# A change to a kernel

A Trainium2 kernel in Tile for eight cores. Each change is traced through the code before it is run; then its result is given, and at the end why.

## The inputs

From the reference program:

~~~python
D_MODEL = 1024
BATCH = 1
SEQ = 1024
DEPTH = 1
BRANCH_WIDTH = D_MODEL // 2
HEAD_DIM = 64
N_BRANCH = 4
CONV_WIDTH_A = BRANCH_WIDTH
CONV_K = 3
NSA_HEADS = BRANCH_WIDTH // HEAD_DIM
NSA_KV_GROUPS = 2
NSA_REP = NSA_HEADS // NSA_KV_GROUPS
NSA_WIDTH = NSA_HEADS * HEAD_DIM
KV_WIDTH = NSA_KV_GROUPS * HEAD_DIM
CMP_BLOCK = 32
CMP_STRIDE = 16
SLC_BLOCK = 64
SLC_TOPN = 16
WIN = 512
Q_BLOCK = 128
NEG = -1e30
FORCE = 1e6
POOL_WINDOWS = (2, 4, 8, 16)
POOL_GROUPS = len(POOL_WINDOWS)
POOL_GROUP_DIM = BRANCH_WIDTH // POOL_GROUPS
POOL_WIDTH = BRANCH_WIDTH
SGU_CHUNK = 128
SGU_GROUPS = 4
SGU_WIDTH = BRANCH_WIDTH
SGU_GROUP_DIM = SGU_WIDTH // SGU_GROUPS
D_FF = 2816
FF_CONV_K = 3
RMS_EPS = 1e-6
IN_SPLITS = (CONV_WIDTH_A, CONV_WIDTH_A, CONV_WIDTH_A, NSA_WIDTH, 6 * KV_WIDTH, 3 * NSA_HEADS,
             POOL_WIDTH, 2 * SGU_WIDTH, N_BRANCH * D_MODEL)
N_IN = sum(IN_SPLITS)
kernel_name = 'hybrid_gated_parallel_mixer'
_drawn_inputs = setup_float32
def setup_float32(seed: int = 0) -> dict:
    key = jax.random.key(0)
    k = jax.random.split(key, 20)
    f32 = jnp.float32
    nrm = lambda kk, shape: jax.random.normal(kk, shape, f32)
    L = DEPTH
    return {
        'x': nrm(k[0], (BATCH, SEQ, D_MODEL)),
        'norm1_g': 1.0 + 0.1 * nrm(k[1], (L, D_MODEL)),
        'w_in': nrm(k[2], (L, D_MODEL, N_IN)) * D_MODEL ** -0.5,
        'conv_a_w': nrm(k[3], (L, CONV_K, CONV_WIDTH_A)) * CONV_K ** -0.5,
        'qk_norm_g': 1.0 + 0.1 * nrm(k[4], (L, 4, HEAD_DIM)),
        'cmp_pe': 0.5 * nrm(k[5], (L, 2, CMP_BLOCK, HEAD_DIM)),
        'cmp_w1': nrm(k[6], (L, 2, CMP_BLOCK * HEAD_DIM, HEAD_DIM)) * (CMP_BLOCK * HEAD_DIM) ** -0.5,
        'cmp_w2': nrm(k[7], (L, 2, HEAD_DIM, HEAD_DIM)) * HEAD_DIM ** -0.5,
        'pool_w': nrm(k[8], (L, POOL_GROUPS, POOL_GROUP_DIM, POOL_GROUP_DIM)) * POOL_GROUP_DIM ** -0.5,
        'pool_scale': 1.0 + 0.1 * nrm(k[9], (L, POOL_WIDTH)),
        'sgu_norm_g': 1.0 + 0.1 * nrm(k[10], (L, SGU_WIDTH)),
        'sgu_w': nrm(k[11], (L, SGU_GROUPS, SGU_CHUNK, SGU_CHUNK)) * SGU_CHUNK ** -0.5,
        'sgu_b': 1.0 + 0.1 * nrm(k[12], (L, SGU_GROUPS, SGU_CHUNK)),
        'w_branch': nrm(k[13], (L, N_BRANCH, BRANCH_WIDTH, D_MODEL)) * BRANCH_WIDTH ** -0.5,
        'w_o': nrm(k[14], (L, D_MODEL, D_MODEL)) * D_MODEL ** -0.5,
        'norm2_g': 1.0 + 0.1 * nrm(k[15], (L, D_MODEL)),
        'w_up': nrm(k[16], (L, D_MODEL, 2 * D_FF)) * D_MODEL ** -0.5,
        'conv_ff_w': nrm(k[17], (L, FF_CONV_K, D_FF)) * FF_CONV_K ** -0.5,
        'w_down': nrm(k[18], (L, D_FF, D_MODEL)) * D_FF ** -0.5,
    }
def setup_float32(seed=0):
    import zlib
    import numpy as np
    out = dict(_drawn_inputs(seed))
    spreads = {}
    factors = {'qk_norm_g': 8.0, 'sgu_norm_g': 2.76}
    for name, (base, spread) in spreads.items():
        noise = np.random.default_rng([zlib.crc32(name.encode()), seed]).standard_normal(out[name].shape)
        drawn = base * np.exp(spread * noise) if base else spread * noise
        out[name] = __import__('jax').numpy.asarray(drawn.astype(out[name].dtype))
    for name, factor in factors.items():
        out[name] = (out[name] * factor).astype(out[name].dtype)
    return out
def setup_inputs():
    return {k: jnp.asarray(v).astype(jnp.bfloat16) for k, v in setup_float32(0).items()}
~~~

## The kernel

This version passes the check below. Parts that the changes do not touch are left out, as marked.

~~~python
import ml_dtypes
import numpy as np
from contextlib import ExitStack
from concourse import bass, mybir
from concourse.libnrt import PhysicalAddress, get_dma_mask_from_physical, logical_to_physical_core_id
F32 = mybir.dt.float32
BF = mybir.dt.bfloat16
ACT = mybir.ActivationFunctionType
OP = mybir.AluOpType
AX = mybir.AxisListType
GROUPS = [list(range(8))]
NEG = -1e30
def input_shard_spec():
    c = ("core_a", "core_b", "hbm")
    return {"conv_ff_w": (None, None, c), "conv_a_w": (None, None, c)}
def _consts():
    p = np.arange(128)[:, None]
    f = np.arange(128)[None, :]
    ident = (p == f).astype(np.float32)
    mu = np.where(f > p, NEG, 0.0)
    mut = np.where(p > f, NEG, 0.0)
    me = np.where(f <= p, NEG, 0.0)
    met = np.where(p <= f, NEG, 0.0)
    tril = (p <= f).astype(np.float32)
    t = np.arange(1024)
    n = np.arange(128)
    val = (16 * n[:, None] + 31 <= t[None, :]) & (n[:, None] < 63)
    mct = np.where(val, 0.0, NEG)
    mc = mct[:64].T.reshape(8, 128, 64).transpose(1, 0, 2).reshape(128, 512)
    main = np.concatenate([mu, mut, me, met, tril, mc, mct], axis=1)
    krows = np.zeros((3, 8, 3, 128), np.float32)
    krows[0, :, 1, :] = 1
    krows[1, :, 2, :] = 1
    aux = np.zeros((8, 128, 28), np.float32)
    aux[:, :, 0:8] = (t >= 31).astype(np.float32).reshape(8, 128).T[None]
    for c in range(8):
        w = 2 << (c // 2)
        aux[c, :, 8:11] = [w >= 4, w >= 8, w >= 16]
        aux[c, :, 11] = 1.0 / w
        aux[c, :, 12:28] = 1.0 / np.minimum(np.arange(16) + 1.0, w)
    return ident, main, krows.reshape(3, 3072), aux
def kernel(tc, ins, outs):
    nc = tc.nc
    out = outs[0]
    V, S, PE, PL = nc.vector, nc.scalar, nc.tensor, nc.gpsimd
    bf = lambda a: a.astype(ml_dtypes.bfloat16)
    ident_np, main_np, krows_np, aux_np = _consts()
    d_ident = nc.inline_tensor(bf(ident_np), name="c_ident")
    d_main = nc.inline_tensor(bf(main_np), name="c_main")
    d_krows = nc.inline_tensor(bf(krows_np), name="c_krows")
    d_kc = nc.inline_tensor(bf(np.repeat(np.array([[0.], [0.], [1.]]), 128, 1)), name="c_kc")
    d_aux = nc.inline_tensor(aux_np.reshape(1024, 28), name="c_aux")
    pid = nc.sync.partition_id()
# ... lines 54 to 61 left out
    def dma(o, i, eng=None, chain=0, after=None):
        ins_ = (eng or nc.sync).dma_start(out=o, in_=i)
        if after is not None:
            tc.add_manual_dep(ins_.ins, after.ins.name, dep, reason="behind the exchange")
        if chain:
            if len(wq) >= chain:
                tc.add_manual_dep(ins_.ins, wq[-chain].ins.name, dep, reason="throttle")
            wq.append(ins_)
        return ins_
    CH = 3
    with ExitStack() as es:
        cst = es.enter_context(tc.sbuf_pool(name="cst", bufs=1))
        wp = es.enter_context(tc.sbuf_pool(name="wp", bufs=14))
        p1 = ExitStack()
        wk = p1.enter_context(tc.sbuf_pool(name="wk", bufs=1))
        wk2 = p1.enter_context(tc.sbuf_pool(name="wk2", bufs=2))
        ps1 = ExitStack()
        pp = ps1.enter_context(tc.psum_pool(name="pp", bufs=1))
        def mmt(nm="mm"):
            return pp.tile([128, 512], F32, name=nm, tag="mm", bufs=6)
        def tpt(nm="tp"):
            return pp.tile([128, 1024], BF, name=nm, tag="tp", bufs=1)
        xt = cst.tile([128, 1024], BF, name="xt")
        ident = cst.tile([128, 128], BF, name="ident")
        prg = cst.tile([8, 128], BF, name="prg")
        g1t = cst.tile([128, 8], F32, name="g1t")
        dma(prg[:], ins["norm1_g"][0].rearrange("(k p) -> k p", p=128), eng=nc.scalar)
        dma(ident[:], d_ident[:, :], eng=nc.scalar)
        dma(xt[:], x2d[bass.ds(pid * 128, 128), :])
        prow = cst.tile([64, 128], BF, name="prow")
        V.memset(prow[:], 0.0)
        prf = cst.tile([128, 64], F32, name="prf")
        mhalf = cst.tile([128, 8], F32, name="mhalf")
        scr = cst.tile([128, 12], F32, name="scr")
        def mark():
            with tc.issue_after(cc1.last_trigger.ins):
                gn[0] += 1
                return PL.memset(scr[:, gn[0]:gn[0] + 1], 0.0)
        PL.memset(mhalf[:], -0.5)
        def whalf(nm):
            return wp.tile([128, 2048], BF, name=nm, tag="W")
        def wcols(nm, c0, n, ch=CH, after=None):
            r = []
            for u in range(2):
                v_ = whalf("%s_%d" % (nm, u))[:, 0:4 * n].rearrange("p (k n) -> p k n", k=4)
                dma(v_, w_in[512 * u:512 * u + 512, bass.ds(c0, n) if not isinstance(c0, int) else slice(c0, c0 + n)].rearrange("(k p) n -> p k n", p=128), chain=ch, after=after)
                r += [v_[:, k, :] for k in range(4)]
            return r
        w_kva = wcols("w_kva", 2048, 512, 0)
        w_kvb = wcols("w_kvb", 2560, 280, 0)
        wac = cst.tile([128, 8, 5, 64], BF, name="wac")
        def load_wac(i, **kw):
            c0 = (512, 1024, 0, 2840)[i]
            return dma(wac[:, :, i, :], w_in[:, bass.ds((pidp if i > 1 else pid) * 64 + c0, 64)].rearrange("(k p) n -> p k n", p=128), **kw)
        load_wac(0)
        load_wac(1)
        cmain = cst.tile([128, 5 * 128 + 512 + 1024], BF, name="cmain")
        MU, MUT, ME, MET, TRIL = [cmain[:, i * 128:(i + 1) * 128] for i in range(5)]
        MC = cmain[:, 640:1152].rearrange("p (i n) -> p i n", i=8)
        MCT = cmain[:, 1152:2176]
        aux = cst.tile([128, 28], F32, name="aux")
        anyv = aux[:, 0:8]
        R1 = cst.tile([128, 8, 262], BF, name="R1")
        R2 = cst.tile([128, 8, 384], BF, name="R2")
        H = cst.tile([128, 8, 8, 128], BF, name="H")
        TG = cst.tile([128, 8, 4, 128], BF, name="TG")
        ACr = cst.tile([128, 8, 128], BF, name="ACr")
        OB = cst.tile([128, 8, 64], BF, name="OB")
        KC = cst.tile([128, 128], BF, name="KC")
        RX = R1[0:2, :, 0:128]
        ARs = [R2[:, :, 128 * a:128 * a + 128] for a in range(3)]
        cc1 = es.enter_context(tc.collective(
            replica_groups=GROUPS, shared_outs=[R1[:], R2[:], H[:], TG[:], ACr[:], OB[:]], sems=18))
        V.memset(R2[64:128, :, :], 0.0)
        V.memset(KC[:], 0.0)
        def xchg(cc, i, dst, src, acq, **kw):
            inc = cc.remote_dma_broadcast_einops(dst, src, remote_sem=cc.sems[i], **kw)
            cc.wait_inc(cc.sems[i], inc, acquire=acq)
        A2A = dict(rearrange="R p S f -> S p R f")
        AG = dict(repeat="R p f -> S p R f")
        w1bd = wk.tile([128, 32, 128], BF, name="w1bd", tag="Pm0")
        V.memset(w1bd[0:64, :, 64:128], 0.0)
        PL.memset(w1bd[64:128, :, 0:64], 0.0)
        pe_n = cst.tile([32, 2, 64], BF, name="pe_n")
        w2t = cst.tile([128, 128], BF, name="w2t")
        V.memset(w2t[:], 0.0)
        order = [0, 2, 3, 1]
        ident2 = cst.tile([128, 128], BF, name="ident2")
        V.tensor_scalar(out=ident2[:], in0=ident[:], scalar1=2.0, scalar2=None, op0=OP.mult)
        tp = tpt()
        PE.transpose(tp[:, 0:8], prg[:], ident[0:8, 0:8])
        V.tensor_copy(g1t[:], tp[:, 0:8])
        g1 = g1t[:].unsqueeze(2)
        st = cst.tile([128, 2], F32, name="st")
        rst = cst.tile([128, 1], F32, name="rst")
        junk = wk.tile([128, 1024], BF, name="junk", tag="t2")
        S.activation(junk[:], xt[:], ACT.Square, accum_out=st[:, 0:1])
        V.tensor_scalar(out=st[:, 1:2], in0=st[:, 0:1], scalar1=1.0 / 1024, scalar2=1e-6, op0=OP.mult, op1=OP.add)
        r0pow = PL.tensor_tensor(out=rst[:], in0=st[:, 1:2], in1=mhalf[:, 0:1], op=OP.pow)
        hn = wk.tile([128, 1024], BF, name="hn", tag="t1")
        V.tensor_scalar(out=hn[:], in0=xt[:], scalar1=rst[:], scalar2=None, op0=OP.mult)
        hT = cst.tile([128, 8, 128], BF, name="hT")
        tph = pp.tile([128, 1024], BF, name="tph", tag="o", bufs=1)
        tph2 = tpt("tph2")
        for k in range(8):
            PE.transpose((tph if k < 4 else tph2)[:, k % 4 * 128:(k % 4 + 1) * 128], hn[:, k * 128:(k + 1) * 128], ident[:])
        V.tensor_tensor(out=hT[:, 0:4], in0=tph[:, 0:512].rearrange("p (k s) -> p k s", k=4),
                        in1=g1[:, 0:4].to_broadcast([128, 4, 128]), op=OP.mult)
        for k in range(4, 8):
            S.activation(hT[:, k, :], tph2[:, (k - 4) * 128:(k - 3) * 128], ACT.Copy, scale=g1t[:, k:k + 1])
        for u, sem in ((0, 2), (1, 17)):
            xchg(cc1, sem, H[:, :, 4 * u:4 * u + 4, :].rearrange("p r k s -> p r (k s)"),
# ... lines 174 to 179 left out
        with tc.issue_after(hsent.ins):
            wdup = PL.tensor_copy(wac[:, :, 4, :], wac[:, :, 2, :])
        hM = [hT[:, k, :] for k in range(8)]
        w_q = wcols("w_q", 1536, 512, 0, after=hsent)
        with tc.issue_after(r0pow.ins):
            for r0, src in ((8, ins["norm2_g"][0].rearrange("(k p) -> k p", p=128)),
                            (16, ins["sgu_norm_g"][0].rearrange("(k p) -> k p", p=128)),
                            (20, ins["pool_scale"][0].rearrange("(k p) -> k p", p=128))):
                dma(prow[r0:r0 + src.shape[0], :], src, eng=nc.gpsimd)
            dma(prow[32:36, 0:64], ins["qk_norm_g"][0], eng=nc.gpsimd)
            for u in range(2):
                dma(prow[36:39, 64 * u:64 * u + 64], ins["conv_a_w"][0], eng=nc.gpsimd)
        kva, kvb = mmt("kva"), mmt("kvb")
        for k in range(8):
            PE.matmul(kva[:], hM[k], w_kva[k], start=k == 0, stop=k == 7)
        cvn = wk.tile([128, 2, 2, 64], BF, name="cvn")
# ... lines 196 to 198 left out
        B1 = wk.tile([128, 8, 262], BF, name="B1", tag="B1")
        B2 = wk.tile([64, 8, 384], BF, name="B2", tag="B2")
        with tc.issue_after(r0pow.ins):
            PL.memset(B1[:, :, 192:193], 1.0)
            PL.memset(B1[:, :, 257:258], 1.0)
            PL.memset(B1[:, :, 261:262], 0.0)
        tpc = pp.tile([128, 1024], BF, name="tpc", tag="o", bufs=1)
        for g in range(2):
            kv_end = PE.transpose(tpc[:, g * 128:(g + 1) * 128], cvn[:, g].rearrange("p i d -> p (i d)"), ident[:])
        V.tensor_copy(B1[:, 0:4, 0:128], tpc[:, 0:128].unsqueeze(1).to_broadcast([128, 4, 128]))
        V.tensor_copy(B1[:, 4:8, 0:128], tpc[:, 128:256].unsqueeze(1).to_broadcast([128, 4, 128]))
        for g in range(2):
            S.copy(B1[:, 4 * g:4 * g + 4, 128:192], kva[:, 384 + 64 * g:448 + 64 * g].unsqueeze(1).to_broadcast([128, 4, 64]))
        ge = wk.tile([128, 24], F32, name="ge")
        S.activation(ge[:], kvb[:, 256:280], ACT.Exp, scale=-1.0)
        V.tensor_scalar(out=ge[:], in0=ge[:], scalar1=1.0, scalar2=None, op0=OP.add)
        V.reciprocal(ge[:], ge[:])
        V.tensor_copy(B1[:, :, 258:261], ge[:].rearrange("p (h c) -> p h c", h=8))
        V.tensor_copy(B1[:, 0:4, 193:257], kvb[:, 128:192].unsqueeze(1).to_broadcast([128, 4, 64]))
        S.copy(B1[:, 4:8, 193:257], kvb[:, 192:256].unsqueeze(1).to_broadcast([128, 4, 64]))
        xchg(cc1, 0, R1[:], B1[:], [R1[:]], **A2A)
        a2a1 = mark()
        wm = wcols("wm", pid * 512 + 4376, 512, 0, after=a2a1)
        dma(cmain[:, 0:640], d_main[:, 0:640], after=a2a1)
        dma(aux[:], d_aux[bass.ds(pid * 128, 128), :], after=a2a1)
        dma(R2[64:67, :, :], d_krows[:, :].rearrange("a (r f) -> a r f", r=8), after=a2a1)
        dma(KC[64:67, :], d_kc[:, :])
        dma(pe_n[:], ins["cmp_pe"][0].rearrange("j l d -> l j d"))
        for j in range(2):
            dma(w2t[64 * j:64 * j + 64, 64 * j:64 * j + 64], ins["cmp_w2"][0, j])
        w1c = whalf("w1c")[:].rearrange("p (l f) -> p l f", l=32)
        for j in range(2):
            dma(w1c[64 * j:64 * j + 64], ins["cmp_w1"][0, j].rearrange("(l d) f -> d l f", d=64), chain=CH, after=a2a1)
        dma(cmain[:, 640:2176], d_main[:, 640:2176], chain=CH, after=a2a1)
        wsv = wcols("wsv", 3864, 512, after=a2a1)
        sq = wk.tile([128, 12, 64], F32, name="sq")
        rq = cst.tile([128, 12], F32, name="rq")
        S.activation(sq[:, 8:10, :], kva[:, 256:384].rearrange("p (g d) -> p g d", g=2), ACT.Square)
        S.activation(sq[:, 10:12, :], kvb[:, 0:128].rearrange("p (g d) -> p g d", g=2), ACT.Square)
        rsq_ts, rsq_pw = [None], [None]
        def rsq(a, b):
            V.tensor_reduce(out=rq[:, a:b], in_=sq[:, a:b, :], axis=AX.X, op=OP.add)
            rsq_ts[0] = V.tensor_scalar(out=rq[:, a:b], in0=rq[:, a:b], scalar1=1.0 / 64, scalar2=1e-6, op0=OP.mult, op1=OP.add)
            with tc.issue_after(wdup.ins):
              with tc.issue_after(cc1.last_trigger.ins):
                rsq_pw[0] = PL.tensor_tensor(out=rq[:, a:b], in0=rq[:, a:b], in1=mhalf[:, 0:b - a], op=OP.pow)
        qn = wk.tile([128, 8, 64], BF, name="qn")
        kn = wk.tile([128, 4, 64], BF, name="kn")
        rsq(8, 12)
        V.tensor_tensor(out=kn[:, 0:2, :], in0=kva[:, 256:384].rearrange("p (g d) -> p g d", g=2),
                        in1=rq[:, 8:10].unsqueeze(2).to_broadcast([128, 2, 64]), op=OP.mult)
        V.tensor_tensor(out=kn[:, 2:4, :], in0=kvb[:, 0:128].rearrange("p (g d) -> p g d", g=2),
                        in1=rq[:, 10:12].unsqueeze(2).to_broadcast([128, 2, 64]), op=OP.mult)
        def q_part():
# ... lines 253 to 262 left out
            tpq = pp.tile([128, 1024], BF, name="tpq", tag="o", bufs=1)
            for h in range(8):
                PE.transpose(tpq[0:64, h * 128:(h + 1) * 128], qn[:, h, :], ident[:])
            with tc.high_priority():
                S.activation(B2[:, 0:4, 0:128], tpq[0:64, 0:512].rearrange("p (h s) -> p h s", h=4), ACT.Copy, scale=prf[0:64, 32:33])
                V.tensor_scalar(out=B2[:, 4:8, 0:128], in0=tpq[0:64, 512:1024].rearrange("p (h s) -> p h s", h=4),
                                scalar1=prf[0:64, 32:33], scalar2=None, op0=OP.mult)
            xchg(cc1, 1, R2[0:64], B2[:], [R2[0:64]], **A2A)
            yield
        ACs = wk.tile([128, 8, 128], BF, name="ACs")
        ub = wk.tile([128, 514], F32, name="ub")
        pl = wk.tile([128, 528], F32, name="pl")
        ab = wk.tile([128, 512], F32, name="ab")
        lo, hi = slice(0, 64), slice(64, 128)
        ac_last, gate_last = [kv_end], [None]
        def br_ac():
# ... lines 279 to 282 left out
            def bp(kh):
                for hb in range(2):
                    with tc.issue_after(ac_last[0].ins):
                        for k in range(4 * kh, 4 * kh + 4):
                            m_ = PE.matmul(pbp[hb][:], wac[:, k, 2 + hb:4 + hb, :], H[:, 4 * hb:4 * hb + 4, k, :], start=k == 0, stop=k == 7)
                    ac_last[0] = m_
# ... lines 289 to 297 left out
            for hb in range(2):
                p_ca = pca[hb]
                me_, ot = (lo, hi) if hb == 0 else (hi, lo)
                ac = wk.tile([128, 512], F32, name="ac")
                S.copy(ac[me_], p_ca[ot])
# ... lines 303 to 305 left out
            for hb in range(2):
                p_bp = pbp[hb]
                me_, ot = (lo, hi) if hb == 0 else (hi, lo)
                if hb == 0:
                    bp(1)
# ... lines 311 to 315 left out
        def mix(a_, b_, na=1, nb=1):
            for n_, _ in enumerate(a_):
                if n_ % na == na - 1:
                    for _i in range(nb):
                        next(b_, None)
        def br_ac_vec():
            t1 = wk.tile([128, 528], F32, name="t1", tag="t1")
            t2 = wk.tile([128, 528], F32, name="t2", tag="t2")
            with tc.issue_after(rsq_pw[0].ins):
                PL.tensor_add(t1[:, 1:528], pl[:, 1:528], pl[:, 0:527])
            y = wk.tile([128, 512], F32, name="ya")
            S.activation(y[:], ub[:, 0:512], ACT.Copy, scale=prf[:, 36:37])
            with tc.issue_after(rsq_ts[0].ins):
                V.scalar_tensor_tensor(out=y[:], in0=ub[:, 1:513], scalar=prf[:, 37:38], in1=y[:], op0=OP.mult, op1=OP.add)
            V.scalar_tensor_tensor(out=y[:], in0=ub[:, 2:514], scalar=prf[:, 38:39], in1=y[:], op0=OP.mult, op1=OP.add)
            yield
            for u, r_ in ((0, lo), (1, hi)):
                V.tensor_tensor(out=ACs[0:64, 4 * u:4 * u + 4, :].rearrange("p r s -> p (r s)"), in0=ab[r_], in1=y[r_], op=OP.mult)
            for a_, b_, s_, c_ in ((t2, t1, 2, 8), (t1, t2, 4, 9), (t2, t1, 8, 10)):
                n0 = 2 * s_ - 1
                V.scalar_tensor_tensor(out=a_[:, n0:528], in0=b_[:, n0 - s_:528 - s_], scalar=aux[:, c_:c_ + 1],
                                       in1=b_[:, n0:528], op0=OP.mult, op1=OP.add)
            yield
            sc_ = wk.tile([128, 16], F32, name="sc_")
# ... lines 340 to 346 left out
        def gates(i):
            TS = wk.tile([128, 8, 2, 128], BF, name="TS%d" % i, tag="B%d" % (i + 1))
            for b in range(2):
                for hb in range(2):
                    ps = mmt("pg")
                    for k in range(8):
                        gate_last[0] = PE.matmul(ps[:], wm[k][:, (2 * i + b) * 128:(2 * i + b + 1) * 128], H[:, 4 * hb:4 * hb + 4, k, :], start=k == 0, stop=k == 7)
                        if k % 4 == 3:
                            yield
                    S.activation(TS[:, 4 * hb:4 * hb + 4, b, :], ps[:].rearrange("p (r s) -> p r s", r=4), ACT.Tanh, scale=0.5)
            xchg(cc1, 4 + i, TG[:, :, 2 * i:2 * i + 2, :].rearrange("p r b s -> p r (b s)"), TS[:].rearrange("p r b s -> p r (b s)"), [TG[:, :, 2 * i:2 * i + 2, :]], **A2A)
            yield
        def chain_(*gs):
            for g in gs:
                yield from g
        def alt(a_, b_):
            gs = [a_, b_]
            while gs:
                for g in list(gs):
                    try:
                        yield next(g)
                    except StopIteration:
                        gs.remove(g)
# ... lines 370 to 373 left out
        with tc.issue_after(ac_last[0].ins):
            PE.transpose(tp[:, 0:64], prow[:], ident[0:64, 0:64])
        V.tensor_copy(prf[:], tp[:, 0:64])
        V.tensor_scalar(out=prf[0:64, 32:33], in0=prf[0:64, 32:33], scalar1=0.125, scalar2=None, op0=OP.mult)
        V.tensor_scalar(out=prf[:, 8:16], in0=prf[:, 8:16], scalar1=0.5, scalar2=None, op0=OP.mult)
        tpk = pp.tile([128, 1024], BF, name="tpk", tag="o", bufs=1)
        with tc.issue_after(ac_last[0].ins):
            for i in range(4):
                PE.transpose(tpk[0:64, i * 128:(i + 1) * 128], kn[:, i, :], ident[:])
        for i in range(4):
            ty, g = i // 2, i % 2
# ... lines 385 to 396 left out
        poolw = cst.tile([128, 8, 128], BF, name="poolw")
        swn = cst.tile([128, 4, 128], BF, name="swn")
        bB = cst.tile([128, 4, 128], BF, name="bB")
        wsu = wcols("wsu", 3352, 512, after=a2a2)
        dma(swn[:], ins["sgu_w"][0].rearrange("g t s -> t g s"), after=a2a2)
        dma(bB[:].rearrange("p g t -> p (g t)"), ins["sgu_b"][0].rearrange("g t -> (g t)").unsqueeze(0).to_broadcast([128, 512]), after=a2a2)
        dma(poolw[64:128], ins["pool_w"][0].rearrange("g (u c) d -> c (g u) d", u=2), after=a2a2)
        hid = wk.tile([128, 64], BF, name="hid")
        def cmp_head():
            V.tensor_copy(w1bd[0:64, :, 0:64], w1c[0:64])
            V.tensor_copy(w1bd[64:128, :, 64:128], w1c[64:128])
            peT = cst.tile([128, 32], BF, name="peT")
            tpp = tpt("tpp")
            with tc.issue_after(ac_last[0].ins):
                PE.transpose(tpp[:, 0:32], pe_n[:].rearrange("l j d -> l (j d)"), ident[0:32, 0:32])
            S.copy(peT[:], tpp[:, 0:32])
            yield
# ... lines 414 to 416 left out
            peb = cst.tile([128, 2], F32, name="peb")
# ... lines 418 to 420 left out
            CT = wk.tile([128, 1024], BF, name="CT", tag="t1")
# ... lines 422 to 426 left out
            ct = wk.tile([128, 64], F32, name="ct")
            th = wk.tile([128, 64], F32, name="th")
            S.activation(th[:, 0:63], hc[:, 0:63], ACT.Tanh, scale=0.5, bias=peb[:, 1:2])
            V.tensor_scalar(out=ct[:, 0:63], in0=hc[:, 0:63], scalar1=peb[:, 0:1], scalar2=0.5, op0=OP.add, op1=OP.mult)
            V.scalar_tensor_tensor(out=hid[:, 0:63], in0=th[:, 0:63], scalar=1.0, in1=ct[:, 0:63], op0=OP.add, op1=OP.mult)
            yield
            yield
        VC = wk.tile([128, 65], BF, name="VC")
        kcs = wk.tile([64, 64], F32, name="kcs")
        rk = cst.tile([64, 2], F32, name="rk")
        kcn = wk.tile([64, 64], BF, name="kcn")
        with tc.issue_after(r0pow.ins):
            PL.memset(VC[:], 0.0)
            PL.memset(VC[:, 64:65], 1.0)
        def cmp_tail():
            kvc = mmt("kvc")
            next(g_, None)
            with tc.issue_after(gate_last[0].ins):
              PE.matmul(kvc[0:63, 0:128], hid[:, 0:63], w2t[:], start=True, stop=True)
            V.tensor_copy(VC[0:63, 0:64], kvc[0:63, 64:128])
            S.activation(kcs[0:63, :], kvc[0:63, 0:64], ACT.Square, accum_out=rk[0:63, 0:1])
            V.tensor_scalar(out=rk[0:63, 1:2], in0=rk[0:63, 0:1], scalar1=1.0 / 64, scalar2=1e-6, op0=OP.mult, op1=OP.add)
            PL.tensor_tensor(out=rk[0:63, 0:1], in0=rk[0:63, 1:2], in1=mhalf[0:63, 0:1], op=OP.pow)
            V.tensor_scalar(out=kcn[0:63, :], in0=kvc[0:63, 0:64], scalar1=rk[0:63, 0:1], scalar2=None, op0=OP.mult)
            yield
            yield
            tpkc = tpt("tpkc")
            next(g_, None)
            with tc.issue_after(gate_last[0].ins):
              PE.transpose(tpkc[0:64, 0:63], kcn[0:63, :], ident[0:63, 0:63])
            V.tensor_scalar(out=KC[0:64, 0:63], in0=tpkc[0:64, 0:63], scalar1=prf[0:64, 33:34], scalar2=None, op0=OP.mult)
            yield
        OS = wk.tile([128, 8, 64], BF, name="OS")
        def qT(i):
            return R2[:, i, 0:128]
        def smax_chunk(i, typ, j0, j1, dst):
            ps = mmt("smx")
            n = (j1 - j0) * 128
            masks = []
            if j1 - 1 == i:
                masks.append((MU, (i - j0) * 128))
            if typ == 1 and j0 == i - 4:
                masks.append((ME, 0))
            PE.matmul(ps[:, 0:n], qT(i), R2[:, j0:j1, 128 + 128 * typ:256 + 128 * typ],
                      start=True, stop=not masks)
            for a, (m, o) in enumerate(masks):
                PE.matmul(ps[:, o:o + 128], ident[:], m, start=False, stop=a == len(masks) - 1)
            V.tensor_reduce(out=dst, in_=ps[:, 0:n], axis=AX.X, op=OP.max)
        pms = [None, None]
        NMXs = [None, None]
        def att_max(hb):
            pms[hb] = pm = wk2.tile([128, 4, 3, 2], F32, name="pm")
            NMXs[hb] = NMX = wk2.tile([128, 4, 67], BF, name="NMX")
            with tc.issue_after(r0pow.ins):
                PL.memset(NMX[:, :, 0:64], 0.0)
            for qi in range(4):
                i = 4 * hb + qi
                for typ in range(2):
                    lo = 0 if typ == 0 else max(0, i - 4)
                    if hb == 0:
                        smax_chunk(i, typ, lo, i + 1, pm[:, qi, typ, 0:1])
                    else:
                        mid = 4 if typ == 0 else lo + 3
                        smax_chunk(i, typ, lo, mid, pm[:, qi, typ, 0:1])
                        smax_chunk(i, typ, mid, i + 1, pm[:, qi, typ, 1:2])
                    yield
        def att_neg(hb):
# ... lines 494 to 496 left out
            for qi in range(4):
                i = 4 * hb + qi
                PE.matmul(psc[:, qi * 64:(qi + 1) * 64], qT(i), KC[:, 0:64], start=True, stop=False)
                PE.matmul(psc[:, qi * 64:(qi + 1) * 64], ident[:], MC[:, i, :], start=False, stop=True)
            with tc.high_priority():
              V.tensor_reduce(out=NMX[:, :, 66:67], in_=psc[:, 0:256].rearrange("p (q n) -> p q n", q=4),
                            axis=AX.X, op=OP.max, negate=True)
              V.tensor_reduce(out=NMX[:, :, 64:66], in_=pm[:, :, 0:2, 0:nch], axis=AX.X, op=OP.max, negate=True)
            yield
            pn = mmt("pn")
            for qi in range(4):
              with tc.issue_after(gate_last[0].ins):
                PE.matmul(pn[0:67, qi * 128:(qi + 1) * 128], NMX[:, qi, :], ident[:], start=True, stop=True)
            with tc.high_priority():
              (S.copy if hb == 0 else V.tensor_copy)(R2[64:67, 4 * hb:4 * hb + 4, 0:128], pn[64:67, :].rearrange("p (q s) -> p q s", q=4))
            yield
        Pms = [None, None]
        Pcs = [None, None]
        def att_exp(hb):
            Pms[hb] = Pm = wk.tile([128, 2, 4 * hb + 4, 512], BF, name="Pm%d" % hb, tag="Pm%d" % hb)
            Pcs[hb] = Pc = wk2.tile([128, 512], BF, name="Pc")
            ps = mmt("sTc")
            PE.matmul(ps[:], KC[:], R2[:, 4 * hb:4 * hb + 4, 0:128], start=True, stop=False)
            PE.matmul(ps[:], ident[:], MCT[:, 512 * hb:512 * hb + 512], start=False, stop=True)
            S.activation(Pc[:], ps[:], ACT.Exp)
            yield
            for j in range(4 * hb + 4):
                for typ in range(2):
                    i0 = max(j, 4 * hb)
                    i1 = 4 * hb + 4 if typ == 0 else min(4 * hb + 4, j + 5)
                    if i1 <= i0:
                        continue
                    a, b = (i0 - 4 * hb) * 128, (i1 - 4 * hb) * 128
                    ps = mmt("sT")
                    masks = []
                    if i0 == j:
                        masks.append((MUT, a))
                    if typ == 1 and i1 == j + 5:
                        masks.append((MET, b - 128))
                    PE.matmul(ps[:, a:b], R2[:, j, 128 + 128 * typ:256 + 128 * typ], R2[:, i0:i1, 0:128],
                              start=True, stop=not masks)
                    for c, (m, o) in enumerate(masks):
                        PE.matmul(ps[:, o:o + 128], ident[:], m, start=False, stop=c == len(masks) - 1)
                    S.activation(Pm[:, typ, j, a:b], ps[:, a:b], ACT.Exp)
                    yield
        pv_last = [None]
        def att_pv(hb):
            Pm, Pc = Pms[hb], Pcs[hb]
            for qp in range(2):
                po = mmt("po")[:, 0:390].rearrange("p (u b d) -> p u b d", u=2, b=3)
                i0 = 4 * hb + 2 * qp
                for u in range(2):
                    i = i0 + u
                    qs = slice((2 * qp + u) * 128, (2 * qp + u + 1) * 128)
                    for typ in range(2):
                        lo = 0 if typ == 0 else max(0, i - 4)
                        for j in range(lo, i + 1):
                            PE.matmul(po[:, u, 1 + typ, :], Pm[:, typ, j, qs], R1[:, j, 128 + 65 * typ:193 + 65 * typ],
                                      start=j == lo, stop=j == i)
                    PE.matmul(po[:, u, 0, :], Pc[:, qs], VC[:], start=True, stop=True)
                    yield
                with tc.high_priority():
                    cf = wk2.tile([128, 2, 3], F32, name="cf")
                    V.reciprocal(cf[:], po[:, :, :, 64])
                    V.tensor_mul(cf[:], cf[:], Gp[:, i0:i0 + 2, :])
                    ow = wk2.tile([128, 2, 3, 64], F32, name="ow")
                    V.tensor_tensor(out=ow[:].rearrange("p u b d -> p (u b) d"),
                                    in0=po.rearrange("p u b d -> p (u b) d")[:, :, 0:64],
                                    in1=cf[:].rearrange("p u b -> p (u b)").unsqueeze(2).to_broadcast([128, 6, 64]), op=OP.mult)
                    oo = wk2.tile([128, 2, 64], F32, name="oo")
                    V.tensor_add(oo[:], ow[:, :, 0, :], ow[:, :, 1, :])
                    pv_last[0] = V.tensor_add(OS[:, i0:i0 + 2, :], oo[:], ow[:, :, 2, :])
                yield
        brT = [None] * 4
        def br_d():
            tpw = tpt("tpw")
            for g in range(4):
                PE.transpose(tpw[:, g * 128:(g + 1) * 128], swn[:, g, :], ident[:])
            WT = cst.tile([128, 4, 128], BF, name="WT")
            V.tensor_tensor(out=WT[:], in0=tpw[:, 0:512].rearrange("p (g t) -> p g t", g=4),
                            in1=TRIL.unsqueeze(1).to_broadcast([128, 4, 128]), op=OP.mult)
            psv, psu = mmt("psv"), mmt("psu")
            for k in range(8):
# ... lines 580 to 586 left out
            vg = wk.tile([128, 512], F32, name="vg")
            uT = wk.tile([128, 4, 128], BF, name="uT")
# ... lines 589 to 592 left out
            ms = cst.tile([128, 4], F32, name="ms")
            vsq = wk.tile([128, 512], BF, name="vsq")
            S.activation(vsq[:], vg[:], ACT.Square, accum_out=ms[:, 0:1])
            V.tensor_scalar(out=ms[:, 1:2], in0=ms[:, 0:1], scalar1=1.0 / 512, scalar2=1e-6, op0=OP.mult, op1=OP.add)
            PL.tensor_tensor(out=ms[:, 2:3], in0=ms[:, 1:2], in1=mhalf[:, 0:1], op=OP.pow)
            vb = wk.tile([128, 512], BF, name="vb")
            V.tensor_scalar(out=vb[:], in0=vg[:], scalar1=ms[:, 2:3], scalar2=None, op0=OP.mult)
            yield
            yield
            ps = mmt("pmix")
            for g in range(4):
                PE.matmul(ps[:, g * 128:(g + 1) * 128], vb[:, g * 128:(g + 1) * 128], WT[:, g, :], start=True, stop=True)
            mx = wk.tile([128, 4, 128], F32, name="mx")
            for g in range(4):
                V.scalar_tensor_tensor(out=mx[:, g, :], in0=ps[:, g * 128:(g + 1) * 128], scalar=prf[:, 16 + g:17 + g],
                                       in1=bB[:, g, :], op0=OP.mult, op1=OP.add)
            odT = cst.tile([128, 4, 128], BF, name="odT")
            V.tensor_mul(odT[:], mx[:], uT[:])
            brT[3] = odT
            yield
        def post_ac():
            oaT = cst.tile([128, 4, 128], BF, name="oaT")
            for u in range(2):
                V.tensor_copy(oaT[64 * u:64 * u + 64], ACr[0:64, u:8:2, :])
            brT[0] = oaT
            ps = mmt("pc")
            for r in range(8):
                PE.matmul(ps[:, (r // 2) * 128:(r // 2 + 1) * 128], poolw[64:128, r, :], ACr[64:128, r, :],
                          start=r % 2 == 0, stop=r % 2 == 1)
            ocT = cst.tile([128, 4, 128], BF, name="ocT")
            V.tensor_tensor(out=ocT[:], in0=ps[:].rearrange("p (g s) -> p g s", g=4),
                            in1=prf[:, 20:24].unsqueeze(2).to_broadcast([128, 4, 128]), op=OP.mult)
            brT[2] = ocT
            yield
        M = cst.tile([128, 8, 128], BF, name="M")
        Mb = cst.tile([128, 8, 128], BF, name="Mb")
        tms = cst.tile([128, 2, 4, 128], BF, name="tms")
        wbs = {}
        m3 = [None]
        def load_wb(br):
            r = []
            for u in range(2):
                v_ = whalf("wb%d%d" % (br, u))[:].rearrange("p (k n) -> p k n", k=2)
                dma(v_, ins["w_branch"][0, br, 256 * u:256 * u + 256, :].rearrange("(k p) n -> p k n", p=128), chain=CH)
                r += [v_[:, 0, :], v_[:, 1, :]]
            wbs[br] = r
        M5, Mb5 = [t_[:].rearrange("p (dh i d) s -> p dh i d s", dh=2, i=2) for t_ in (M, Mb)]
        def merge(n_, i):
# ... lines 641 to 653 left out
            if n_ == 0:
                V.scalar_tensor_tensor(out=ms_, in0=g_, scalar=1.0, in1=p4, op0=OP.add, op1=OP.mult)
            else:
                tm = tms[:, i].rearrange("p (h d) s -> p h d s", h=2)
                V.scalar_tensor_tensor(out=tm, in0=g_, scalar=1.0, in1=p4, op0=OP.add, op1=OP.mult)
                dst = Mb5[:, :, i] if n_ == 3 else ms_
                V.tensor_add(dst, ms_, tm)
        for br in order:
            load_wb(br)
        wo = []
        for hf in range(2):
            r = []
            for u in range(2):
                v_ = whalf("wo%d%d" % (hf, u))[:].rearrange("p (k n) -> p k n", k=4)
                dma(v_, ins["w_o"][0, 512 * u:512 * u + 512, 512 * hf:512 * hf + 512].rearrange("(k p) n -> p k n", p=128), chain=CH)
                r += [v_[:, k, :] for k in range(4)]
            wo.append(r)
        for _ in range(4):
            next(g_)
        for _ in br_ac_vec():
            pass
        Gp = cst.tile([128, 8, 3], F32, name="Gp")
        V.tensor_copy(Gp[:, :, 1:3], R1[:, :, 259:261])
        V.tensor_tensor(out=Gp[:, :, 0], in0=R1[:, :, 258], in1=anyv, op=OP.mult)
        mix(alt(att_max(0), chain_(cmp_head(), cmp_tail())), g_, 4)
        mix(att_neg(0), g_)
        fill = chain_(br_d(), g_, post_ac(), *[merge(n_, i) for i in range(2) for n_ in range(3)])
        mix(alt(att_max(1), att_exp(0)), fill, 2)
        mix(att_neg(1), g_)
        mix(alt(att_exp(1), att_pv(0)), fill, 4)
        for _ in att_pv(1):
            pass
        xchg(cc1, 6, OB[:], OS[:], [OB[:]], **A2A)
        with tc.issue_after(pv_last[0].ins):
            for _ in fill:
                pass
        obT = cst.tile([128, 4, 128], BF, name="obT")
        tpo = tpt("tpo")
        for c in range(4):
            PE.transpose(tpo[:, c * 128:(c + 1) * 128], OB[:, 2 * c:2 * c + 2, :].rearrange("p h d -> p (h d)"), ident[:])
        S.copy(obT[:, 0:2].rearrange("p c s -> p (c s)"), tpo[:, 0:256])
        S.copy(obT[:, 2:4].rearrange("p c s -> p (c s)"), tpo[:, 256:512])
# ... lines 696 to 698 left out
        wu = wf.tile([128, 8, 2, 352], BF, name="wu")
        for i in range(2):
            dma(wu[:, :, i, :], w_up[:, bass.ds(pid * 352 + 2816 * i, 352)].rearrange("(k p) n -> p k n", p=128), chain=CH)
        Hf = H[:].rearrange("p r k s -> p (r k s)")
        H2 = [Hf[:, 4096 * i:4096 * i + 4096].rearrange("p (r k s) -> p r k s", r=8, k=4) for i in range(2)]
        FO = [Hf[:, 4096 * i:4096 * i + 4096].rearrange("p (r f) -> p r f", r=8) for i in range(2)]
        for _ in chain_(merge(3, 0), merge(3, 1)):
            pass
        x2 = wf.tile([128, 1024], F32, name="x2")
        jk2 = wf.tile([128, 1024], BF, name="jk2")
        s2 = cst.tile([128, 8], F32, name="s2")
        x2T = wf.tile([128, 8, 128], BF, name="x2T")
        ones2 = cst.tile([2, 128], BF, name="ones2")
        V.memset(ones2[:], 1.0)
        t_last = [None]
        rows = [mmt("pwo0"), pp.tile([128, 512], F32, name="pwo1", tag="o", bufs=1)]
        def row_mm(hfs, i):
            for hf in hfs:
                for k in (0, 1, 4, 5) if i == 0 else (2, 3, 6, 7):
                    t_last[0] = PE.matmul(rows[hf][:], Mb[:, k, :], wo[hf][k], start=k == 0, stop=k == 7)
# ... lines 719 to 747 left out
        V.tensor_scalar(out=s2[:, 3:4], in0=s2[:, 2:3], scalar1=1.0 / 1024, scalar2=1e-6, op0=OP.mult, op1=OP.add)
        with tc.issue_after(cc1.last_trigger.ins):
            PL.tensor_tensor(out=s2[:, 4:5], in0=s2[:, 3:4], in1=mhalf[:, 0:1], op=OP.pow)
        rhl = cst.tile([128, 2], BF, name="rhl")
# ... lines 752 to 755 left out
        MT = ((0, 128), (128, 128), (256, 96))
        cfw = cst.tile([128, 3, 3], BF, name="cfw")
        cff = cst.tile([128, 3, 3], F32, name="cff")
# ... lines 759 to 762 left out
        dn = [ps2.tile([128, 512], F32, name="dn%d" % i) for i in range(3)]
        RB = wf.tile([128, 1024], F32, name="RB")
        def fmm(nm):
            return ps2.tile([128, 512], F32, name=nm, tag="fmm", bufs=5)
        banks = {}
        up_last = [None]
        def up_steps(a, hb, kh):
            m0, mn = MT[a]
            if kh == 0:
                banks[a, hb] = (fmm("fg"), fmm("fu"))
            for u in range(2):
                for k in range(4):
                    if (a, hb, kh, u, k) == (0, 1, 0, 1, 0):
                        yield
                    up_last[0] = PE.matmul(banks[a, hb][u][0:mn, :], wu[:, 4 * kh + k, u, m0:m0 + mn], H2[kh][:, 4 * hb:4 * hb + 4, k, :],
                              start=kh == 0 and k == 0, stop=kh == 1 and k == 3)
        def up_mm(*a):
            for _ in up_steps(*a):
                pass
        gss, ATs = {}, {}
        def up_tail(a, hb):
            m0, mn = MT[a]
            pg, pu = banks[a, hb]
            if hb == 0:
                gss[a] = wf.tile([128, 1026], F32, name="gs", bufs=2)
                ATs[a] = wf.tile([128, 8, 128], BF, name="AT", bufs=2)
# ... lines 789 to 792 left out
            y = wf.tile([128, 512], F32, name="fy", bufs=2)
# ... lines 794 to 796 left out
            sy = wf.tile([128, 512], F32, name="fsy", bufs=2)
# ... lines 798 to 807 left out
        rr = cst.tile([2, 128], BF, name="rr")
# ... lines 809 to 829 left out
        for hb in range(2):
# ... lines 831 to 833 left out
        for hb in range(2):
# ... lines 835 to 843 left out
                def mask(c):
                    return get_dma_mask_from_physical(logical_to_physical_core_id(arm.logical - r + c), root.phys)
# ... lines 846 to 854 left out
        def down(i, a):
# ... lines 856 to 863 left out
            if a == 2:
                fin = wf.tile([128, n], BF, name="fin%d" % i)
# ... lines 866 to 870 left out
~~~

## The check

Each version is built for the chip and then run in the instruction-level simulator with its race detector on. The run must end, and the outputs must be finite and agree with the reference within bounds. A version can fail by a data race, a semaphore race, a deadlock, NaN or inf, wrong values, a read of memory that it has not written, or a refusal by the build. The simulator fills memory that was never written with NaN and refuses most reads of bytes that still belong to an earlier tile. Tile gives a tile its slot at its first write; tiles of one tag take their slots in the order in which the code first writes them, while other ready work may be reordered; a deadlock over slots is found when the kernel is built.

## Change 1, to the kernel above

~~~diff
--- before.py
+++ after.py
@@ -18,16 +18,14 @@
     f = np.arange(128)[None, :]
     ident = (p == f).astype(np.float32)
     mu = np.where(f > p, NEG, 0.0)
-    mut = np.where(p > f, NEG, 0.0)
     me = np.where(f <= p, NEG, 0.0)
-    met = np.where(p <= f, NEG, 0.0)
     tril = (p <= f).astype(np.float32)
     t = np.arange(1024)
     n = np.arange(128)
     val = (16 * n[:, None] + 31 <= t[None, :]) & (n[:, None] < 63)
     mct = np.where(val, 0.0, NEG)
     mc = mct[:64].T.reshape(8, 128, 64).transpose(1, 0, 2).reshape(128, 512)
-    main = np.concatenate([mu, mut, me, met, tril, mc, mct], axis=1)
+    main = np.concatenate([me, mu, tril, mc], axis=1)
     krows = np.zeros((3, 8, 3, 128), np.float32)
     krows[0, :, 1, :] = 1
     krows[1, :, 2, :] = 1
@@ -115,10 +113,11 @@
             return dma(wac[:, :, i, :], w_in[:, bass.ds((pidp if i > 1 else pid) * 64 + c0, 64)].rearrange("(k p) n -> p k n", p=128), **kw)
         load_wac(0)
         load_wac(1)
-        cmain = cst.tile([128, 5 * 128 + 512 + 1024], BF, name="cmain")
-        MU, MUT, ME, MET, TRIL = [cmain[:, i * 128:(i + 1) * 128] for i in range(5)]
-        MC = cmain[:, 640:1152].rearrange("p (i n) -> p i n", i=8)
-        MCT = cmain[:, 1152:2176]
+        cmain = cst.tile([128, 128 + 512], BF, name="cmain")
+        TRIL = cmain[:, 0:128]
+        MC = cmain[:, 128:640].rearrange("p (i n) -> p i n", i=8)
+        mk9 = cst.tile([128, 640], BF, name="mk9")
+        V.memset(mk9[:], 0.0)
         aux = cst.tile([128, 28], F32, name="aux")
         anyv = aux[:, 0:8]
         R1 = cst.tile([128, 8, 262], BF, name="R1")
@@ -219,7 +218,7 @@
         xchg(cc1, 0, R1[:], B1[:], [R1[:]], **A2A)
         a2a1 = mark()
         wm = wcols("wm", pid * 512 + 4376, 512, 0, after=a2a1)
-        dma(cmain[:, 0:640], d_main[:, 0:640], after=a2a1)
+        dma(mk9[:].rearrange("p (a f) -> p a f", f=128)[:, 0:5:4, :], d_main[:, 0:256].rearrange("p (a f) -> p a f", f=128), after=a2a1)
         dma(aux[:], d_aux[bass.ds(pid * 128, 128), :], after=a2a1)
         dma(R2[64:67, :, :], d_krows[:, :].rearrange("a (r f) -> a r f", r=8), after=a2a1)
         dma(KC[64:67, :], d_kc[:, :])
@@ -229,7 +228,7 @@
         w1c = whalf("w1c")[:].rearrange("p (l f) -> p l f", l=32)
         for j in range(2):
             dma(w1c[64 * j:64 * j + 64], ins["cmp_w1"][0, j].rearrange("(l d) f -> d l f", d=64), chain=CH, after=a2a1)
-        dma(cmain[:, 640:2176], d_main[:, 640:2176], chain=CH, after=a2a1)
+        dma(cmain[:], d_main[:, 256:896], chain=CH, after=a2a1)
         wsv = wcols("wsv", 3864, 512, after=a2a1)
         sq = wk.tile([128, 12, 64], F32, name="sq")
         rq = cst.tile([128, 12], F32, name="rq")
@@ -462,16 +461,14 @@
         def smax_chunk(i, typ, j0, j1, dst):
             ps = mmt("smx")
             n = (j1 - j0) * 128
-            masks = []
-            if j1 - 1 == i:
-                masks.append((MU, (i - j0) * 128))
-            if typ == 1 and j0 == i - 4:
-                masks.append((ME, 0))
-            PE.matmul(ps[:, 0:n], qT(i), R2[:, j0:j1, 128 + 128 * typ:256 + 128 * typ],
-                      start=True, stop=not masks)
-            for a, (m, o) in enumerate(masks):
-                PE.matmul(ps[:, o:o + 128], ident[:], m, start=False, stop=a == len(masks) - 1)
-            V.tensor_reduce(out=dst, in_=ps[:, 0:n], axis=AX.X, op=OP.max)
+            PE.matmul(ps[:, 0:n], qT(i), R2[:, j0:j1, 128 + 128 * typ:256 + 128 * typ], start=True, stop=True)
+            m = mk9[:, 640 - n:640] if j1 - 1 == i else mk9[:, 0:n] if typ == 1 and j0 == i - 4 else None
+            if m is None:
+                V.tensor_reduce(out=dst, in_=ps[:, 0:n], axis=AX.X, op=OP.max)
+            else:
+                jm = wk2.tile([128, 512], BF, name="jm")
+                V.tensor_tensor_reduce(out=jm[:, 0:n], in0=ps[:, 0:n], in1=m, scale=1.0, scalar=-3e38,
+                                       op0=OP.add, op1=OP.max, accum_out=dst)
         pms = [None, None]
         NMXs = [None, None]
         def att_max(hb):
@@ -516,9 +513,10 @@
             Pms[hb] = Pm = wk.tile([128, 2, 4 * hb + 4, 512], BF, name="Pm%d" % hb, tag="Pm%d" % hb)
             Pcs[hb] = Pc = wk2.tile([128, 512], BF, name="Pc")
             ps = mmt("sTc")
-            PE.matmul(ps[:], KC[:], R2[:, 4 * hb:4 * hb + 4, 0:128], start=True, stop=False)
-            PE.matmul(ps[:], ident[:], MCT[:, 512 * hb:512 * hb + 512], start=False, stop=True)
+            PE.matmul(ps[:], KC[:], R2[:, 4 * hb:4 * hb + 4, 0:128], start=True, stop=True)
             S.activation(Pc[:], ps[:], ACT.Exp)
+            PL.affine_select(out=Pc[:], in_=Pc[:], pattern=[[1, 512]], compare_op=OP.is_ge, fill=1e-30,
+                             base=512 * hb - 31, channel_multiplier=-16)
             yield
             for j in range(4 * hb + 4):
                 for typ in range(2):
@@ -528,16 +526,15 @@
                         continue
                     a, b = (i0 - 4 * hb) * 128, (i1 - 4 * hb) * 128
                     ps = mmt("sT")
-                    masks = []
-                    if i0 == j:
-                        masks.append((MUT, a))
+                    PE.matmul(ps[:, a:b], R2[:, j, 128 + 128 * typ:256 + 128 * typ], R2[:, i0:i1, 0:128],
+                              start=True, stop=True)
+                    S.activation(Pm[:, typ, j, a:b], ps[:, a:b], ACT.Exp)
+                    if typ == 1 and i0 == j:
+                        PL.affine_select(out=Pm[:, :, j, a:a + 128], in_=Pm[:, :, j, a:a + 128], pattern=[[0, 2], [1, 128]],
+                                         compare_op=OP.is_ge, fill=0.0, base=0, channel_multiplier=-1)
                     if typ == 1 and i1 == j + 5:
-                        masks.append((MET, b - 128))
-                    PE.matmul(ps[:, a:b], R2[:, j, 128 + 128 * typ:256 + 128 * typ], R2[:, i0:i1, 0:128],
-                              start=True, stop=not masks)
-                    for c, (m, o) in enumerate(masks):
-                        PE.matmul(ps[:, o:o + 128], ident[:], m, start=False, stop=c == len(masks) - 1)
-                    S.activation(Pm[:, typ, j, a:b], ps[:, a:b], ACT.Exp)
+                        PL.affine_select(out=Pm[:, 1, j, b - 128:b], in_=Pm[:, 1, j, b - 128:b], pattern=[[-1, 128]],
+                                         compare_op=OP.is_gt, fill=0.0, base=0, channel_multiplier=1)
                     yield
         pv_last = [None]
         def att_pv(hb):
~~~

### Trace

1. Hunks in order.
 - `_consts`: `mut`, `met` and `mct` leave `main`, which becomes `[me, mu, tril, mc]`, 128+128+128+512 = 896 columns.
 - Tiles: `cmain` goes from 2176 to 640 BF columns; `mk9` [128, 640] BF is new and is zeroed by `V.memset`.
 - First DMA: `d_main[:, 0:256]` goes into blocks 0 and 4 of `mk9`.
 - Second DMA: `d_main[:, 256:896]` goes into `cmain`.
 - `smax_chunk`: the mask matmuls go; masked chunks use `V.tensor_tensor_reduce` with `jm` (wk2, 2 slots).
 - `att_exp`, compressed part: the `MCT` matmul goes; `PL.affine_select` on `Pc` follows the exponential.
 - `att_exp`, main part: the `MUT` and `MET` matmuls go; `PL.affine_select` on `Pm` follows the exponential.

2. Constant layout. `me` is at 0:128, `mu` at 128:256, `tril` at 256:384 and `mc` at 384:896. The view `[:, 0:5:4, :]` picks blocks 0 and 4, so `mk9` is [me, 0, 0, 0, mu]. Source and destination are both [128, 2, 128]. `cmain` receives 640 columns, with `TRIL = cmain[:, 0:128]` holding tril and `MC = cmain[:, 128:640]` holding mc. The indices agree. The memset and the DMA write the same tile, so Tile orders them as a write after a write, and later reads of `mk9` follow both.

3. Does `smax_chunk` take the right mask slice?
 - hb 0, i=0: n=128, slice 512:640, which is mu.
 - hb 0, i=3: n=512, slice 128:640, which is three zero blocks and mu; me is not touched.
 - hb 1, i=4, typ 1: lo=0, mid=3. Chunk 0..3 has j1-1=2, not 4, and j0 = i-4, so the slice is 0:384: me, 0, 0. Chunk 3..5 has n=256, slice 384:640: 0, mu.
 - hb 1, i=7, typ 0: chunk 0..4 gets no mask, and chunk 4..8 has n=512 and ends in mu.
 - One chunk needing both masks would need n=640, and `mid = ... lo + 3` prevents that.
 The masks match the removed matmuls.

4. Are the operands of the new reduction legal? `ps` is the one PSUM tensor input and `m` is SBUF BF, so the rule of the Trainium skill's PSUM page, at most one PSUM tensor input for a VectorE instruction, is kept. Both start at partition 0. `jm` is BF in SBUF and holds -1e30 within range. `dst` is a [128, 1] slice of `pm`, which is F32, so the running maximum is not kept in BF. The initial -3e38 is a finite fp32. Whether the builder objects to the BF elementwise output is not something the printed lines show; `S.activation(junk[:], ..., accum_out=st[:, 0:1])` has a BF output beside an F32 accumulator as well. No refusal follows from what is visible.

5. Space: `cmain` falls by 3072 bytes per partition, `mk9` adds 1280 and `jm` adds 2×1024. The net is +256 bytes. The total cannot be formed from the printed lines, and the growth is small.

6. Do the removed matmuls leave an open accumulation group? Every remaining matmul in these places has `start=True, stop=True` into its own `mmt` tile, so each group is complete.

7. Are the `Pm` selects geometrically right? `Pm` has keys on partitions and queries along the free axis. The diagonal select keeps f - p >= 0; the removed `mut` had NEG where p > f. It runs in the typ 1 trip and covers both types through `pattern=[[0, 2], [1, 128]]`. For j=4, hb=1, typ 0 writes its diagonal before, and i1=8 > i0=4 for typ 1, so the select is reached. For hb=0, j=3 the type 1 range is 3..4, also reached. The far select keeps p - f > 0; `met` had NEG where p <= f. For hb=1, j=0: i0=4, i1=5, b=128, columns 0:128; for j=3: i1=8, columns 384:512. With hb=0, i1=4 never equals j+5. The surviving positions are right. GpSimd touches only SBUF here.

8. Is the order ACT, PL, PE held? `S.activation` writes `Pm` or `Pc`, the select rewrites the same bytes, and `att_pv` reads them. Tile tracks these accesses and emits the semaphores. The select works in place on its own partitions, so no Q7 core reads another core's partitions. The select waits for an exponential whose inputs precede it and do not need a later PL instruction; no cycle shows.

9. Does the compressed select give the right survivors? It keeps 512·hb - 31 + f - 16p >= 0, that is t >= 16p + 31. For p=63 this needs t >= 1039, beyond 1023, so rows 63 to 127 are always filled, as `n < 63` required. With fill 1e-30, a query t < 31 sums 128 × 1e-30 = 1.28e-28 in the ones column, its reciprocal is about 7.8e27, and `anyv` is 0. The denominator is finite, so the final result for these queries can be zero as before.

10. What does the exponential see before the select? `att_neg` still adds `MC` to `psc` and reduces with `negate=True`. Columns 0 to 62 of a query t < 31 are all NEG, and column 63 also, since `mct` has NEG at n=63. The maximum is therefore about -1e30 and `NMX[:, :, 66:67]` becomes +1e30 in BF. The matmul with `ident` and the copy put that into row 66 of `R2`, and `d_kc` gives `KC` row 66 the value 1.

11. Before the change, `MCT` added -1e30 to the same PSUM elements and cancelled this value, leaving exp(0). That matmul is removed. In `att_exp(0)`, columns 0 to 30 of `ps` now hold a score plus 1e30, and `S.activation(Pc[:], ps[:], ACT.Exp)` takes exp(1e30). Nothing clamps the argument. The true exponential exceeds every fp32 and BF value, so the natural result is inf in `Pc`, in every partition. This occurs for query block 0, in every head's core and on every schedule.

12. Does the main part also overflow? `qk_norm_g` is multiplied by 8 on both q and k, and `prf` applies 0.125. Normalised products over 64 elements have spread about 8, so scores have spread about 0.125·64·8 = 64. The shift covers only valid keys, while the exponential now also runs on future keys with no mask added. Query 0 of a diagonal block in block 0 has one valid key; 127 future keys can exceed it by well over 89, past the fp32 limit of exp. So inf appears in `Pm` too.

13. Does the select remove it? A true select writes 0 or 1e-30 in each masked position, and step 7 and step 9 show that every such position is covered. Then `att_pv` reads finite values and the output would agree. The remaining question is whether inf in an intermediate tile counts. The check lists NaN or inf as a failure of its own, beside wrong values; whether it inspects each instruction's result is not shown. The Trainium skill's ScalarE page gives +Inf → +Inf for exp, but gives no finite cap for large finite inputs.

14. Weighing: geometry, masks, orders and operands close. The one certain oddity is that `Pc` receives exp(1e30) in columns 0:31, and the overflow in `Pm` is near certain. If non-finite intermediates are caught, the first stop is the compressed exponential of `att_exp(0)`; if not, the selects discard all of it and the version passes. The forecast is failure through inf on the way, held with moderate confidence.

Verdict before the run: it produces NaN or inf (chance of passing: 42 in 100).

### Result

The version produced NaN or inf.

~~~text
concourse.bass_interp.WorkerFailure: Worker process crashed during simulation: 1 (exit code 1), 2 (exit code 1), 3 (exit code 1), 4 (exit code 1), 5 (exit code 1), 6 (exit code 1), 7 (exit code 1), 8 (exit code 1)
Worker 1 raised bass_rust.NonfiniteError: dt.float32@sTc_670_set:[[512, 128], [1, 512]]_acted has 4208 nonfinite elements, 6.4208984375%
(The other workers' errors are in this exception's `raised`, and on stderr.)
~~~

## Trying a fix

Steps 10 to 12 found it. The `sTc` exponential reports 4208 nonfinite elements: 3968 are the 31 columns with +1e30 times 128 partitions, and 240 are other unselected overflows. Clamping arguments at 80 before `Exp` is needed there and in masked `sT` tiles.

~~~diff
--- before.py
+++ after.py
@@ -515,4 +515,5 @@
             ps = mmt("sTc")
             PE.matmul(ps[:], KC[:], R2[:, 4 * hb:4 * hb + 4, 0:128], start=True, stop=True)
+            V.tensor_scalar(out=ps[:], in0=ps[:], scalar1=80.0, scalar2=None, op0=OP.min)
             S.activation(Pc[:], ps[:], ACT.Exp)
             PL.affine_select(out=Pc[:], in_=Pc[:], pattern=[[1, 512]], compare_op=OP.is_ge, fill=1e-30,
@@ -529,4 +530,6 @@
                     PE.matmul(ps[:, a:b], R2[:, j, 128 + 128 * typ:256 + 128 * typ], R2[:, i0:i1, 0:128],
                               start=True, stop=True)
+                    if i0 == j or (typ == 1 and i1 == j + 5):
+                        V.tensor_scalar(out=ps[:, a:b], in0=ps[:, a:b], scalar1=80.0, scalar2=None, op0=OP.min)
                     S.activation(Pm[:, typ, j, a:b], ps[:, a:b], ACT.Exp)
                     if typ == 1 and i0 == j:
~~~

exp(80) is about 5.5e34, finite in F32 and BF, and the selects still discard every masked position. Valid arguments lie near or below zero, apart from BF rounding of the maximum, so the clamp leaves them alone. It writes F32 in place and adds no tile. The remaining risk is a second fault in the selects or in `tensor_tensor_reduce`, which the early stop may have hidden; that risk is modest. Chance of passing: 83 in 100.

The patched version passed the check.

The run confirms that the kernel passes with both clamps and all three selects; the patched version was not run on a chip. The patch removes the overflow by bounding the argument before `Exp`. Since the selects overwrite every clamped result that could have overflowed, as the code reads, it changes no value that is used and only quiets the check. It puts a VectorE pass between matmul and exponential in two `sTc` and 20 `sT` tiles. The `sT` clamp was not tested alone. "other unselected overflows" is loose: the later select covers those 240 too.

## Why change 1 failed

The rule, from the check and the message: a non-finite result of an `S.activation` fails, even one that the next instruction overwrites. Before the change the mask matmuls protected these lines, since they brought the masked scores down before the exponential.

The printed `affine_select` covers every masked place of `Pc` with 1e-30, and `anyv` zeroes queries t < 31. On a chip this overflow would be discarded by the select, as the code reads, and only the checker objects; not run.

The trace in hindsight. The forecast was right. Steps 10 and 11 decided it, and both hold. The trace did not derive the other 240 elements. The result settles the doubt of step 13: a non-finite intermediate fails although the select would overwrite it. The patched version keeps `V.tensor_tensor_reduce` with the BF `jm` and all the selects, which closes step 4's doubt about the builder and bears out steps 7 to 9; the values are shown right in the simulator only. Step 12's second overflow, in `Pm`, is not in the one worker's error that is printed, and the patched version clamps those tiles, so no run shows or refutes it. Step 10 rested partly on `att_neg`, whose opening lines are left out; the deciding reductions are printed.

To carry over. When a change moves a mask from before an exponential to after it, compute the exponential's argument at the masked places, above all in rows with no valid key, whose negated maximum is about +1e30; this check fails on the inf even if the next instruction overwrites it.
